# A change to a kernel

A Trainium2 kernel in raw Bass. Each change is traced through the code before it is run; then its result is given, and at the end why.

## The inputs

From the reference program:

~~~python
D_MODEL = 2048
BATCH = 1
SEQ = 256
DEPTH = 2
N_A_LAYERS = max(DEPTH // 2, 1)
N_B_LAYERS = DEPTH - N_A_LAYERS
SSM_EXPAND = 2
D_INNER = SSM_EXPAND * D_MODEL
SSM_HEAD_DIM = 64
SSM_HEADS = D_INNER // SSM_HEAD_DIM
SSM_GROUPS = 8
D_STATE = 128
D_CONV = 4
CHUNK = 128
GN = SSM_GROUPS * D_STATE
CONV_DIM = D_INNER + 2 * GN
D_IN_PROJ = D_INNER + CONV_DIM + SSM_HEADS
ATT_HEAD_DIM = 64
ATT_HEADS = D_MODEL // ATT_HEAD_DIM
KV_HEADS = 4
Q_PER_KV = ATT_HEADS // KV_HEADS
Q_WIDTH = ATT_HEADS * ATT_HEAD_DIM
KV_WIDTH = KV_HEADS * ATT_HEAD_DIM
WINDOW = 128
ROT_DIM = ATT_HEAD_DIM // 4
ROPE_THETA = 500000.0
ALPHA = (2.0 * DEPTH) ** 0.25
BETA = (8.0 * DEPTH) ** -0.25
EPS = 1e-5
DEPTH_2 = 1
N_MIXERS = 2
GRID_W = 64
NA_HEADS = 16
NA_HEAD_DIM = D_MODEL // NA_HEADS
WIN_H = 8
WIN_W = 16
ML_PROJ_FACTOR = 2
ML_INNER = ML_PROJ_FACTOR * D_MODEL
ML_HEADS = 4
ML_HEAD_DIM = ML_INNER // ML_HEADS
ML_QKV_BLOCK = 4
ML_CONV_K = 4
ML_CHUNK = 64
MLP_HIDDEN = 4 * D_MODEL
def setup_inputs(seed=0):
    out = dict(first_inputs(seed))
    for name, value in second_inputs(seed + 1).items():
        if name != "x":
            out[name + "_2"] = value
    return out
def setup_inputs(seed=0):
    import zlib
    import numpy as np
    out = dict(_drawn_inputs(seed))
    spreads = {}
    factors = {'a_conv_b': 5.252,
     'a_norm_w': 7.383,
     'kv_b': 8.0,
     'b_q_bias': 8.0,
     'b_sinks': 8.0,
     'norm_mix_2': 7.775,
     'norm_mlp_2': 9.415,
     'na_q_gain_2': 8.0,
     'na_k_gain_2': 8.0,
     'na_rel_bias_2': 2.903}
    for name, (base, spread) in spreads.items():
        noise = np.random.default_rng([zlib.crc32(name.encode()), seed]).standard_normal(out[name].shape)
        drawn = base * np.exp(spread * noise) if base else spread * noise
        out[name] = __import__('jax').numpy.asarray(drawn.astype(out[name].dtype))
    for name, factor in factors.items():
        out[name] = (out[name] * factor).astype(out[name].dtype)
    return out
~~~

## The kernel

This version passes the check below. Parts that the changes do not touch are left out, as marked.

~~~python
import numpy as np
import concourse.bass as bass
from concourse import mybir
from concourse.alu_op_type import AluOpType as ALU
from contextlib import ExitStack
F32 = mybir.dt.float32
F32R = mybir.dt.float32r
I32 = mybir.dt.int32
ACT = mybir.ActivationFunctionType
AX = mybir.AxisListType
P = 128
T = 256
D = 2048
# ... lines 14 to 32 left out
    before = np.where(i[None, :] <= i[:, None], 0.0, NEG)
# ... lines 34 to 45 left out
class Unit:
    def __init__(self, stage, n, src, first, nk, feat=False, apart=None):
        self.stage, self.n, self.src, self.first, self.nk, self.feat, self.apart = stage, n, src, first, nk, feat, apart
        self.rows = 4 if feat else 2
        self.tiles = nk // self.rows
def plan():
    units, slots = [], []
    def unit(*args, **kw):
# ... lines 54 to 61 left out
    def features(stage, n, src):
        return unit(stage, n, src, 4 * n, 16, feat=True)
    for g in range(GROUPS):
# ... lines 65 to 70 left out
        slots.extend(unit("z", g, "w_z", 8 * g, 16))
    held_back(*[unit("ao", n, "w_ao", 16 * n, 32, apart="end" if n == 3 else None) for n in range(4)])
    slots.extend(unit("kv", 0, "w_kv", 0, 16, apart="start"))
    for n in range(4):
        slots.extend(unit("q", n, "w_bi", 8 * n, 16))
    for n in range(8):
        slots.extend(features("gate", n, "w_gate"))
    held_back(*[unit("bo", n, "w_bo", 8 * n, 16, apart="end" if n == 3 else None) for n in range(4)])
    for n in range(3):
        slots.extend(unit("v2", n, "w_qkv", 8 * n, 16, apart=None if n else "start"))
    for n in range(4):
        slots.extend(unit("k2", n, "w_qkv", 32 + 16 * n, 16))
        slots.extend(unit("q2", n, "w_qkv", 40 + 16 * n, 16))
    slots.extend(unit("v2", 3, "w_qkv", 24, 16))
    held_back(*[unit("o", n, "w_o", 8 * n, 16) for n in range(4)])
    for half in range(2):
        for n in range(8):
            slots.extend(unit("w1", 8 * half + n, "w_1", 8 * (8 * half + n), 16))
        held_back(*[unit("w2", 4 * half + n, "w_2", 64 * half + 16 * n, 32, apart="end" if half and n == 3 else None) for n in range(4)])
    visits = []
    i = 0
    while i < len(slots):
        u, j = slots[i]
        n = units[u].tiles
        for _ in range(PAUSES.get((units[u].stage, units[u].n, j), 0)):
# ... lines 96 to 98 left out
        if units[u].feat:
            if i == 0:
                products = [(i, h, b, p) for h in range(4) for p in range(3) for b in range(2)]
            else:
                products = [(i, 4 * j + h, b, p) for p in ((3, 2) if j % 2 == 0 or i < 8 else (2, 3)) for h in range(4) for b in range(2)]
            visits.append((i, None, products))
# ... lines 105 to 115 left out
        elif units[u].apart == "end" and j == n - NH:
            for t in range(2):
                for m in range(NH):
                    split = t and m == NH - 1 and units[u].stage == "w2"
                    products = [(a, k, t, 10 + 3 * half + p) for half in range(2) for a, k, _, p in some(t, range(3), m)] if split else some(t, range(3), m)
                    visits.append((i + m * t, i + NH + 1 + (t and m > NH - 3), products))
# ... lines 122 to 128 left out
def marks(units, slots, visits):
    last = {}
    for v, (_, _, products) in enumerate(visits):
        for m, (i, k, t, p) in enumerate(products):
            u = slots[i][0]
            last["used", i] = v, m
            last["end", u, t] = v, m
            if 10 <= p < 13:
                last["half"] = v, m
    used, end, count, where = {}, {}, {}, {}
    for n, at in enumerate(sorted(set(last.values()))):
        count[at] = n + 1
    for key, at in last.items():
# ... lines 142 to 149 left out
def feed(slots, visits):
    n = len(slots)
    out = [([], [], []) for _ in visits]
# ... lines 153 to 155 left out
    on = {"fetched": 1, "high": 1, "low": 1}
    def advance(orders, done, reach, limit=None):
# ... lines 158 to 177 left out
    for orders, (i, limit, _) in zip(out, visits):
# ... lines 179 to 181 left out
UNITS, SLOTS, VISITS = plan()
MARK, USED, END, AT, HALF = marks(UNITS, SLOTS, VISITS)
FEED = feed(SLOTS, VISITS)
INDEX = {(x.stage, x.n): u for u, x in enumerate(UNITS)}
ASIDE = [SLOTS.index((INDEX[stage, 0], 2)) for stage in ("kv", "v2")]
ORDER = [(g, n) for g in range(GROUPS) for n in ("B", "C", "x0", "x1", "x2", "x3")]
def ended(stage, n, half=1):
    return AT[INDEX[stage, n], half]
# ... lines 190 to 196 left out
TURNED = turned_tiles()
TURNED_AT = {(k, t): n + 1 for n, (ks, ts) in enumerate(TURNED) for k in ks for t in ts}
SEMS = ("act", "dve",
        "second", "high", "low", "aside", "weights", "x_high", "x_low",
# ... lines 201 to 204 left out
        "xres", "x1_out", "x1_in", "gb", "kvb", "res", "centred", "ln_ps", "ln_ev", "ln_high", "ln_low", "affine", "cols", "pos", "rope",
        "kv", "krows", "kt_ps", "kt", "qb0", "qb1", "qadd", "roped", "qt_ps", "qt", "sc_ps", "sm", "es", "e_es", "ex", "pn", "p_turned", "p_stored0", "p_stored1", "p_loaded0", "p_loaded1", "o_ps", "ot",
        "gpart", "gsum", "g_tanh", "g_z", "g_high", "g_low",
        "squares", "r1", "r2", "v2", "zeros", "bias0", "bias1", "hsq", "hr", "hn", "kq_ps", "kq_t", "k_turned", "k_stored", "k_loaded", "s2_ps", "s2", "nm2", "ex2", "pn2", "p2_ps", "p2", "edges", "o2_ps",
        "o_high", "o_low", "x3r", "x3_scaled", "x3_ps", "x3_high", "x3_low",
        "relu", "h_turned", "h_stored", "h_loaded", "h_high", "h_low", "w2r", "out")
class Waits:
    def __init__(self, eng, own=None):
        self.eng, self.mine, self.seen, self.told = eng, own, {}, 0
    def wait_ge(self, sem, n):
        if self.seen.get(sem.name, 0) < n:
            self.eng.wait_ge(sem, n)
            self.seen[sem.name] = n
    def own(self, instruction):
        instruction.then_inc(self.mine, 1)
        self.told += 1
        return self.told
# ... lines 222 to 237 left out
def build(nc, a):
    ctx = ExitStack()
    with ctx:
        S = {name: ctx.enter_context(nc.semaphore("s_" + name)) for name in SEMS}
# ... lines 242 to 255 left out
        ps = ctx.enter_context(nc.psum_tensor("ps", [P, 8, 512], F32))
# ... lines 257 to 263 left out
        RES = KEEP + 6400
# ... lines 265 to 273 left out
        res = Region(RES, 16384)("res", [P, 2, D])
# ... lines 275 to 285 left out
        sums = rest("sums", [P, 2, 2, T])
# ... lines 287 to 330 left out
        p_squares = [Region(YT + at, 3072)(f"p_squares{i}", [P, 768]) for i, at in enumerate((12288, 28672))]
# ... lines 332 to 351 left out
        area = Region(REST, 12288)
        x3_squares = Region(area.at, 4096)("x3_squares", [P, 1024])
        x3_rows = [Region(area.at + 4096 + 4096 * n, 4096)(f"x3_rows{n}", [P, 4, 256]) for n in range(2)]
        x3_way = nc.dram_tensor("x3_way", [BY_DRAM, P, 1024], F32).ap()
        rl = area("rl", [P, 2, 512])
        h_squares = area("h_squares", [P, 1024])
        h_rows = area("h_rows", [P, 4, 256])
        h_way = nc.dram_tensor("h_way", [16, P, 1024], F32).ap()
        def C(name):
            o, n = CST[name]
            return cst[:, o:o + n]
        def R(name, i=0, rows=P):
            o = PAR[name][0] + i
            return par[0:rows, o:o + 1]
        def by_tok(ap):
            return ap.rearrange("p (t h) -> p t h", t=2)
        ident = C("ident")
        dt_tok = by_tok(small[:, 0:128])
        stats = small[:, 0:48].rearrange("p (t c s) -> p t c s", t=2, c=4)
        mv = small[:, 48:52].rearrange("p (t s) -> p t s", t=2)
        rs, lt1, lt2, var = ([small[:, 52 + 2 * i + t:53 + 2 * i + t] for t in range(2)] for i in range(4))
        sqs = small[:, 64:72].rearrange("p (t c) -> p t c", t=2)
        r1, r1m, rt1, rt2, rms = (small[:, 72 + 2 * i:74 + 2 * i] for i in range(5))
        gqk = small[:, 82:83]
        hs, hx, ht1, ht2, hr = (small[:, 84 + 8 * i:92 + 8 * i] for i in range(5))
        al = small[0:64, 128:129]
        r2 = small[:, 130:132]
        ms, st1, st2, rr = (small[:, 136 + 2 * i:138 + 2 * i] for i in range(4))
        cos, sin = (by_tok(small[:, 160 + 16 * i:176 + 16 * i]) for i in range(2))
        pos = small[:, 192:194].bitcast(I32)
        posf = small[:, 194:196]
        gm, bm = small[:, 196:212], small[:, 212:228]
        def banks(u):
            return (0, 1) if u % 2 == 0 else (2, 3)
        def main_and_rest(u):
            b = banks(u)[0]
            return ps[:, b:b + 2, 0:T], ps[:, b:b + 2, T:2 * T]
        def place(g, n):
            if n[0] == "x":
                return xs[g % 2][:, int(n[1]), :]
            return bc[g % 2][:, "BC".index(n), :]
        def taps(g, n):
            blk = 4 * g + int(n[1]) if n[0] == "x" else 32 + 8 * "BC".index(n) + g
            return [cwb[:, blk * 4 + k:blk * 4 + k + 1] for k in range(4)], cwb[:, 192 + blk:193 + blk]
        blocks_of = [ORDER[2 * n:2 * n + 2] for n in range(24)]
        def gate_of(g):
            return xs[(g + 1) % 2][:, :, :].rearrange("p (t j) a -> p t (j a)", t=2)
        def square_of(j):
            return dec[:, :, :].rearrange("p h t -> p (h t)")[:, T * (j - 1):T * j]
        def made_at(g, n):
            return ORDER.index((g, n)) + 1
        def halves(i):
            return [slice(0, 512), slice(512, 1024)] if i == 0 else [slice(0, 1024)]
        def high_at(i, k=1):
            return i + 2 if i or k else 1
        def in_reach(i):
            return sm2[:, i, :].rearrange("p (t z) -> p t z", t=2)
        def by_columns(z):
            return z.rearrange("p k (r c) -> p k c r", r=4)
        def in_columns(z):
            return z.rearrange("p k (c r) -> p k c r", r=4)
        def x3_columns(z, n, t):
            return z[:, 4 * n:4 * n + 4, t * P:t * P + P].rearrange("p k (i b) -> p k i b", i=4)
        def x3_turned_rows(n, t):
            return x3_rows[n % 2][:, :, :].rearrange("p i (k t b) -> p t k i b", k=4, t=2)[:, t]
        def hidden_columns(z, U):
            return z[:, 4 * (U % 8):4 * (U % 8) + 4, :].rearrange("p k (t i b) -> p (k t) i b", t=2, i=4)
        def chunk(k):
            return 1 + k // 4 if k else 0
        def quad_spans():
            return (0, slice(0, P)), (1, slice(P, 384))
# ... lines 423 to 432 left out
        def sync_program(eng):
            w = Waits(eng)
            side = Side()
            def fetch(kind, i, n):
                if kind == "x":
                    k = slice(i, i + n)
# ... lines 439 to 441 left out
                if i >= NL:
                    w.wait_ge(S["weights"], USED[i - NL])
                u, j = SLOTS[i]
                eng.dma_start(raw[:, i % NL, c], a[UNITS[u].src][UNITS[u].first + j, :, c]).then_inc(S["second"] if n else s_raw[i % NL], 16)
            def store(n, t):
                c = slice(512 * n, 512 * n + 512)
                w.wait_ge(S["w2r"], 2 * (4 + n) + t + 1)
                eng.dma_start(a["out"][0, :, c].rearrange("(r c) d -> c r d", r=4)[32 * t:32 * t + 32], res[:, t, c]).then_inc(S["out"], 16)
                yield
            def store_last():
                for half in range(2):
                    c = slice(1536 + 256 * half, 1792 + 256 * half)
                    w.wait_ge(S["w2r"], 16 + half)
                    eng.dma_start(a["out"][0, :, c].rearrange("(r c) d -> c r d", r=4)[32:64], res[:, 1, c]).then_inc(S["out"], 16)
# ... lines 456 to 487 left out
            for U in range(16):
                side.at(ended("w1", U) + 4, turned_hidden(U))
            for n in range(4):
                for t in range(2 if n < 3 else 1):
                    side.at(ended("w2", 4 + n, t) + (n < 3), store(n, t))
# ... lines 493 to 496 left out
            side.at(ended("w2", 7, 1), store_last())
            for v, orders in enumerate(FEED):
# ... lines 499 to 505 left out
            side.rest(len(VISITS) - 1)
            w.wait_ge(S["out"], 9 * 16)
        def gpsimd_program(eng):
            w = Waits(eng)
            def lows_aside(layer):
# ... lines 511 to 513 left out
                for n in range(3):
                    at = 11 * layer + n
                    ks, _ = TURNED[n]
                    o = slice(ks[0], ks[-1] + 1), slice(0, P)
# ... lines 518 to 544 left out
            eng.dma_start(res[:, :, :], a["x"]).then_inc(S["xres"], 16)
            w.wait_ge(S["y_low"], 32)
            for n, name in enumerate(("ln_g", "ln_b")):
# ... lines 548 to 556 left out
            for n in range(4):
                c = slice(512 * n, 512 * n + 512)
                for row in range(2):
                    eng.dma_start(x1_way[:, c].rearrange("(c t r) d -> r c t d", t=2, r=2)[row], res[64 * row:64 * row + 64, :, c]).then_inc(S["x1_out"], 16)
                w.wait_ge(S["x1_out"], 32 * (n + 1))
                eng.dma_start(res[:, :, c], x1_way[:, c].rearrange("(t p) d -> p t d", t=2)).then_inc(S["x1_in"], 16)
                w.wait_ge(S["x1_in"], 16 * (n + 1))
            w.wait_ge(S["ot"], 8)
            for n, name in enumerate(("ln_g", "ln_b")):
# ... lines 566 to 581 left out
        def scalar_program(eng):
# ... lines 583 to 589 left out
            def high(kind, i, n):
                if kind == "x":
                    k = slice(i, i + n)
# ... lines 593 to 597 left out
                if i >= NH:
                    w.wait_ge(S["weights"], USED[i - NH])
                copy(whi[:, i % NH, c], raw[:, i % NL, c]).then_inc(S["high"], 1)
            def time_steps():
# ... lines 602 to 610 left out
                act(ACT.Exp, al, R("alog", rows=64)).then_inc(S["dt_al"], 1)
            def copy_others(u, out, columns=False):
                w.wait_ge(S["weights"], END[u, 0])
                w.wait_ge(S["weights"], END[u, 1])
# ... lines 615 to 618 left out
            def in_proj(n):
# ... lines 620 to 624 left out
                for b, (g, x) in enumerate(blocks_of[n]):
# ... lines 626 to 634 left out
                for b, x in enumerate(blocks_of[n]):
# ... lines 636 to 638 left out
            def gate_values(g):
# ... lines 640 to 642 left out
                for t in range(2):
                    w.wait_ge(S["weights"], END[u, t])
                    act(ACT.Tanh, gate_of(g)[:, t, :], ps[:, banks(u)[t], :], scale=0.5).then_inc(S["z_tanh"], 1)
# ... lines 646 to 672 left out
            def turned(layer, n):
# ... lines 674 to 676 left out
                buf, bank = lnt[:, at % 4, :], ps[:, 4 + at % 4, :]
# ... lines 678 to 683 left out
                for j, k in enumerate(ks):
                    scale, shift = (R("g0", k), R("b0", k)) if layer == 0 else (gm[:, k:k + 1], bm[:, k:k + 1])
                    last = act(ACT.Identity, buf[:, j * width:j * width + width], bank[:, j * width:j * width + width], scale=scale, bias=shift)
                last.then_inc(S["ln_ev"], 1)
# ... lines 688 to 690 left out
            def square(c):
                for t in range(2):
                    m = 2 * c + t
                    w.wait_ge(S["squares"], m)
                    act(ACT.Square, junk[:, :], res[:, t, 512 * (c % 4):512 * (c % 4) + 512], accum_out=sqs[:, t, c % 4:c % 4 + 1]).then_inc(S["squares"], 1)
# ... lines 696 to 748 left out
            def values(n):
                u = INDEX["v2", n]
                w.wait_ge(S["r1"], 1)
                for t in range(2):
                    w.wait_ge(S["weights"], END[u, t])
                    act(ACT.Identity, v2[:, t, 512 * n:512 * n + 512], ps[:, banks(u)[t], :], scale=r1[:, t:t + 1]).then_inc(S["v2"], 1)
                yield
            def head_norm(m):
# ... lines 757 to 759 left out
                for t in range(2):
                    for h in range(4):
                        c = 4 * t + h
                        w.wait_ge(S["weights"], END[u, t])
                        w.wait_ge(S["hsq"], 8 * m + c)
                        act(ACT.Square, junk[:, 0:P], ps[:, banks(u)[t], h * P:h * P + P], accum_out=hs[:, c:c + 1]).then_inc(S["hsq"], 1)
# ... lines 766 to 771 left out
                for t in range(2):
                    for h in range(4):
                        c = 4 * t + h
                        act(ACT.Identity, kq[:, m % 2, t, h * P:h * P + P], ps[:, banks(u)[t], h * P:h * P + P], scale=hr[:, c:c + 1]).then_inc(S["hn"], 1)
# ... lines 776 to 786 left out
            def near(n):
# ... lines 788 to 805 left out
                def part(m):
                    k = 4 * n + m
                    w.wait_ge(S["o2_ps"], 4 * n + m + 2)
                    both, hi, _ = parts_of_o(k)
# ... lines 810 to 835 left out
            def hidden(U):
                u = INDEX["w1", U]
                yield
                w.wait_ge(S["h_turned"], U)
                for t in range(2):
                    w.wait_ge(S["weights"], END[u, t])
                    act(ACT.Relu, rl[:, t, :], ps[:, banks(u)[t], :]).then_inc(S["relu"], 1)
                yield 9
                if U >= 8:
                    w.wait_ge(S["weights"], END[INDEX["w2", 3], 1])
# ... lines 846 to 870 left out
            for U in range(16):
                side.at(ended("w1", U), hidden(U))
            for n in range(4):
                side.at(ended("w1", 2 + n) + 5, third_squares(n))
            for v, orders in enumerate(FEED):
# ... lines 876 to 878 left out
            side.rest(len(VISITS) - 1)
        def vector_program(eng):
# ... lines 881 to 889 left out
            def stt(out, x, s, op, y, op2):
                return eng.scalar_tensor_tensor(out, x, s, y, op, op2)
            def low(kind, i, n):
                if kind == "x":
                    k = slice(i, i + n)
# ... lines 895 to 897 left out
                c = slice(512, 1024) if i in ASIDE else halves(i)[n or 0]
# ... lines 899 to 906 left out
            def better(out, t1, t2, q):
# ... lines 908 to 912 left out
                return stt(out, t1, 1.5, ALU.add, out, ALU.mult)
            def time_steps():
# ... lines 915 to 920 left out
                ts(x, ps[0:64, 7, 0:T], R("dtb", rows=64), ALU.add).then_inc(S["dt_raw"], 1)
# ... lines 922 to 938 left out
                for n in range(7, 0, -1):
                    w.wait_ge(mine, q)
                    q = own(stt(p, p, 1.0 / (2 * n + 1), ALU.add, s2, ALU.mult))
# ... lines 942 to 944 left out
                q = own(stt(p, p, 1.0, ALU.add, s, ALU.mult))
                w.wait_ge(mine, q)
                stt(dt, p, 2.0, ALU.mult, mx, ALU.add).then_inc(S["dt"], 1)
# ... lines 948 to 962 left out
            def rope_tables():
# ... lines 964 to 987 left out
                for part, c in ((kh, cs[0]), (kh, cs[1]), (kl, cs[0]), (kh, cs[2]), (kl, cs[1]), (kl, cs[2]), (kh, cs[3])):
                    w.wait_ge(mine, q)
                    q = own(stt(r, part, -c, ALU.mult, x, ALU.add))
# ... lines 991 to 1002 left out
                for n in (13, 11, 9, 7, 5, 3):
                    w.wait_ge(mine, qs)
                    qs = own(stt(sn, sn, (-1.0) ** ((n - 1) // 2) / fact[n], ALU.add, h2, ALU.mult))
                    w.wait_ge(mine, qc)
                    qc = own(stt(cn, cn, (-1.0) ** ((n + 1) // 2) / fact[n + 1], ALU.add, h2, ALU.mult))
                yield
                w.wait_ge(mine, qs)
                qs = own(stt(sn, sn, 1.0, ALU.add, r, ALU.mult))
                w.wait_ge(mine, qc)
                qc = own(stt(cn, cn, -0.5, ALU.add, h2, ALU.mult))
# ... lines 1013 to 1015 left out
                q = own(stt(sin.rearrange("p t f -> p (t f)"), sn, 2.0, ALU.mult, cn, ALU.mult))
# ... lines 1017 to 1037 left out
            def in_proj(n):
# ... lines 1039 to 1042 left out
                last = {}
                for s in (1, 2, 3):
                    for b in range(2):
                        t, _ = taps(*blocks_of[n][b])
# ... lines 1047 to 1049 left out
                        w.wait_ge(mine, last.get(b, 0))
                        i = stt(z[:, s:T], sums[:, n % 2, b, 0:T - s], t[3 - s], ALU.mult, z[:, s:T], ALU.add)
                        if s == 3:
                            i.then_inc(S["conv"], 1)
                        else:
                            last[b] = own(i)
# ... lines 1056 to 1058 left out
                for b, x in enumerate(blocks_of[n]):
# ... lines 1060 to 1062 left out
                    stt(z, th[:, b, :], 1.0, ALU.add, z, ALU.mult).then_inc(S["made"], 1)
            def scan(g):
# ... lines 1065 to 1094 left out
                for j in range(4):
                    stt(y2[:, j, :], X[:, j, :], R("d", 4 * g + j), ALU.mult, ps[:, 4 + j // 2, (j % 2) * T:(j % 2) * T + T], ALU.add).then_inc(S["ysum"], 1)
# ... lines 1097 to 1122 left out
                for j in range(4):
# ... lines 1124 to 1126 left out
                    stt(y2[:, j, :], y2[:, j, :], cwb[:, 272 + 4 * g + j:273 + 4 * g + j], ALU.mult, ps[:, 7, 0:T], ALU.mult).then_inc(S["yn"], 1)
# ... lines 1128 to 1136 left out
            def gate_values(g):
# ... lines 1138 to 1140 left out
                for t in range(2):
                    w.wait_ge(S["z_tanh"], 2 * g + t + 1)
                    stt(z[:, t, :], z[:, t, :], 1.0, ALU.add, ps[:, banks(u)[t], :], ALU.mult).then_inc(S["z_made"], 1)
# ... lines 1144 to 1149 left out
            def residual(layer, n, t):
                c = slice(512 * n, 512 * n + 512)
# ... lines 1152 to 1156 left out
                w.wait_ge(S["weights"], END[u, t])
                stt(res[:, t, c], res[:, t, c], ALPHA, ALU.mult, ps[:, banks(u)[t], :], ALU.add).then_inc(S["res"], 1)
                w.wait_ge(S["res"], 8 * layer + 2 * n + t + 1)
                return own(eng.bn_stats(stats[:, t, n, :], res[:, t, c]))
# ... lines 1161 to 1176 left out
            def centre(c, t, q):
                r = slice(512 * c, 512 * c + 512)
                w.wait_ge(mine, q)
                ts2(res[:, t, r], res[:, t, r], mv[:, t, 0:1], ALU.subtract, rs[t], ALU.mult).then_inc(S["centred"], 1)
            def ln_low(layer, n):
                at = 11 * layer + n
                ks, tiles = TURNED[n]
                o = slice(ks[0], ks[-1] + 1), slice(tiles[0] * P, tiles[-1] * P + P)
# ... lines 1185 to 1193 left out
            def layer_norm(layer):
# ... lines 1195 to 1216 left out
                for c in range(4):
                    r = slice(512 * c, 512 * c + 512)
# ... lines 1219 to 1221 left out
                    for t in range(2):
                        w.wait_ge(S["centred"], 8 * layer + 8)
                        qs.append(own(tt(ALU.mult, res[:, t, r], res[:, t, r], lngb[:, 0, r])))
                    for t in range(2):
                        w.wait_ge(mine, qs[t])
                        tt(ALU.add, res[:, t, r], res[:, t, r], lngb[:, 1, r]).then_inc(S["affine"], 1)
# ... lines 1228 to 1233 left out
            def scale_of_x2():
# ... lines 1235 to 1239 left out
                stt(r1m, r1, 1.0 / P, ALU.mult, r1, ALU.mult).then_inc(S["r1"], 1)
                stt(gqk, R("qg"), 128.0 ** -0.5, ALU.mult, R("kg"), ALU.mult).then_inc(S["r1"], 1)
                yield
            def scale_of_x3():
                yield 2
                q = guess(r2, rms, rt1, rt2, mean_square(16))
                yield
                q = own(better(r2, rt1, rt2, q))
                yield
                q = own(better(r2, rt1, rt2, q))
                q = own(better(r2, rt1, rt2, q))
                w.wait_ge(mine, q)
                tt(ALU.mult, r2, r2, r2).then_inc(S["r2"], 1)
            def keys():
# ... lines 1254 to 1257 left out
                for t in range(2):
                    b = banks(u)[t]
                    w.wait_ge(S["weights"], END[u, t])
# ... lines 1261 to 1267 left out
            def queries(g):
# ... lines 1269 to 1272 left out
                for t in range(2):
                    w.wait_ge(S["weights"], END[u, t])
                    tt(ALU.add, qt[:, t, :], ps[:, banks(u)[t], :], qb[:, g % 2, :]).then_inc(S["qadd"], 1)
# ... lines 1276 to 1278 left out
            def quad(Q):
# ... lines 1280 to 1301 left out
                for pr in range(2):
                    c = slice(2 * pr, 2 * pr + 2)
# ... lines 1304 to 1319 left out
            def gates(n):
# ... lines 1321 to 1327 left out
                q = own(stt(gz, gate[:, n % 2, 1, :], 1.0, ALU.add, gz, ALU.mult))
                w.wait_ge(mine, q)
                w.wait_ge(S["ot"], n + 1)
                stt(gz, gz, 0.5, ALU.mult, ot[:, k:k + 2, :].rearrange("p k t -> p (k t)"), ALU.mult).then_inc(S["g_z"], 1)
# ... lines 1332 to 1403 left out
            def into_x(n):
                u = INDEX["o", n]
                c = slice(512 * n, 512 * n + 512)
                yield
                for t in range(2):
                    w.wait_ge(S["affine"], 8 + 2 * n + t + 1)
                    w.wait_ge(S["squares"], 2 * n + t + 1)
                    w.wait_ge(S["weights"], END[u, t])
                    tt(ALU.add, res[:, t, c], res[:, t, c], ps[:, banks(u)[t], :]).then_inc(S["x3r"], 1)
                if n < BY_DRAM:
# ... lines 1414 to 1417 left out
                    eng.transpose(x3_squares[:, :].rearrange("p (c j t b) -> p t j c b", c=4, j=4, t=2),
                                  res[:, :, c].rearrange("p t (j c a) -> p t j c a", j=4, c=4)).then_inc(S["row_turned"], 1)
# ... lines 1420 to 1430 left out
                for half in range(2):
                    for i in range(2):
                        k = 4 * n + 2 * half + i
                        w.wait_ge(S["x3_high"], 4 * n + 2 * half + 2)
                        stt(xlo[:, k, :], ps[:, 4 + (2 * n + half) % 4, i * T:i * T + T], R("mlp", k), ALU.mult,
                            xhi[:, k, :].bitcast(F32), ALU.subtract).then_inc(S["x3_low"], 1)
            def hidden(U):
                yield 2
                w.wait_ge(S["relu"], 2 * U + 2)
                x = rl[:, :, :].rearrange("p t f -> p (t f)")
                q = own(tt(ALU.mult, x, x, x))
                w.wait_ge(mine, q)
                w.wait_ge(S["h_stored"], 16 * U)
                eng.transpose(h_squares[:, :].rearrange("p (c j t b) -> p t j c b", c=4, j=4, t=2),
                              rl[:, :, :].rearrange("p t (j c a) -> p t j c a", j=4, c=4)).then_inc(S["h_turned"], 1)
                yield 9
                w.wait_ge(S["h_loaded"], 64 * (U + 1))
                w.wait_ge(S["h_high"], U + 1)
                tt(ALU.subtract, hidden_columns(hlo, U), h_rows[:, :, :].rearrange("p i (m b) -> p m i b", m=8),
                   hidden_columns(hhi, U).bitcast(F32)).then_inc(S["h_low"], 1)
            def out_of(n, *tiles):
                u = INDEX["w2", n]
                c = slice(512 * (n % 4), 512 * (n % 4) + 512)
                if n < 7:
                    yield
                for t in tiles:
                    w.wait_ge(S["r2"], 1)
                    if n % 4 < BY_DRAM:
                        w.wait_ge(S["row_turned"], GROUPS + n % 4 + 1)
                    else:
                        w.wait_ge(S["x3_ps"], 2 * (n % 4 - BY_DRAM) + 2)
                    w.wait_ge(S["w2r"], 2 * (n - 4) + t + 1)
                    w.wait_ge(S["x3r"], 2 * (n % 4) + t + 1)
                    w.wait_ge(S["squares"], 8 + 2 * (n % 4) + t + 1)
                    w.wait_ge(S["weights"], END[u, t])
                    stt(res[:, t, c], ps[:, banks(u)[t], :], r2[:, t:t + 1], ALU.mult, res[:, t, c], ALU.add).then_inc(S["w2r"], 1)
                yield
            def out_last():
                w.wait_ge(S["weights"], HALF)
                stt(res[:, 1, 1536:2048], ps[:, banks(INDEX["w2", 7])[1], :], r2[:, 1:2], ALU.mult, res[:, 1, 1536:2048], ALU.add).then_inc(S["w2r"], 1)
                w.wait_ge(S["w2r"], 16)
                w.wait_ge(S["weights"], END[INDEX["w2", 7], 1])
                stt(res[:, 1, 1792:2048], ps[:, 4, 0:256], r2[:, 1:2], ALU.mult, res[:, 1, 1792:2048], ALU.add).then_inc(S["w2r"], 1)
                yield
            scaled = {}
            side.at(9, time_steps())
            side.at(19, rope_tables())
            for n in range(24):
                side.at(ended("in", n), in_proj(n))
            for g in range(GROUPS):
                side.at(scan_at(g), scan(g))
                side.at(ended("z", g), gate_values(g))
            for layer, stage in enumerate(("ao", "bo")):
                for n in range(3):
                    side.at(ended(stage, n), add_done(layer, n))
                side.at(ended(stage, 3, 0), layer_norm_first(layer))
                side.at(ended(stage, 3), layer_norm(layer))
            side.at(ended("kv", 0), keys())
            for g in range(4):
                side.at(ended("q", g), queries(g))
            for Q in range(8):
                side.at(quad_at(Q), quad(Q))
            for n in range(8):
                side.at(ended("gate", n), gates(n))
            side.at(quad_at(7) + 5, second_norm_columns())
            side.at(ended("bo", 3) + 17, scale_of_x2())
            for n in range(4):
                side.at(ended("k2", n), head_norm(2 * n))
                side.at(ended("k2", n) + 7, turned_keys(n))
# ... lines 1500 to 1503 left out
            side.at(ended("w1", 6), scale_of_x3())
            for U in range(16):
                side.at(ended("w1", U), hidden(U))
            for n in range(8):
                if n < 7:
                    side.at(ended("w2", n), out_of(n, 0, 1))
                else:
                    side.at(ended("w2", n, 0), out_of(n, 0))
                    side.at(ended("w2", n, 1), out_last())
            for v, orders in enumerate(FEED):
# ... lines 1514 to 1519 left out
            side.rest(len(VISITS) - 1)
        def tensor_program(eng):
            w = Waits(eng)
            side = Side()
            def mul(out, x, y, start=True, stop=True):
                return eng.matmul(out, x, y, start=start, stop=stop, skip_group_check=True)
            def flip(out, x):
                return eng.transpose(out, x, ident if x.shape[0] == P else cst[0:x.shape[0], 0:x.shape[0]])
            def wait_for_banks(u):
                if u < 2:
                    return
                x = UNITS[u - 2]
                n = x.n
                if x.stage == "in":
                    w.wait_ge(S["sum"], n + 1)
                elif x.stage == "z":
                    w.wait_ge(S["z_made"], 2 * n + 2)
                elif x.stage in ("ao", "bo"):
                    w.wait_ge(S["res"], 8 * (x.stage == "bo") + 2 * n + 2)
                elif x.stage == "kv":
                    w.wait_ge(S["kv"], 4)
                elif x.stage == "q":
                    w.wait_ge(S["qadd"], 2 * n + 2)
                elif x.stage == "gate":
                    w.wait_ge(S["gsum"], n + 1)
                elif x.stage == "v2":
                    w.wait_ge(S["v2"], 2 * n + 2)
                elif x.stage in ("k2", "q2"):
                    w.wait_ge(S["hn"], 16 * n + 8 + 8 * (x.stage == "q2"))
                elif x.stage == "o":
                    w.wait_ge(S["x3r"], 2 * n + 2)
                elif x.stage == "w1":
                    w.wait_ge(S["relu"], 2 * n + 2)
                else:
                    w.wait_ge(S["w2r"], 2 * n + 2)
            def factor(x, k, tiles, part):
                high = part == 0
                if x.stage in ("in", "z"):
                    w.wait_ge(S["x_high" if high else "x_low"], chunk(k) + 1)
                    return (xhi, xlo)[part]
                if x.stage == "ao":
                    w.wait_ge(S["y_high" if high else "y_low"], k + 1)
                    return (yhi, ylo)[part]
                if x.stage in ("kv", "q", "gate", "v2", "k2", "q2"):
                    at = max(TURNED_AT[k, t] for t in tiles)
                    w.wait_ge(S["ln_high" if high else "ln_low"], at + (11 if x.stage in ("v2", "k2", "q2") else 0))
                    return (xhi, xlo)[part]
                if x.stage == "bo":
                    w.wait_ge(S["g_high" if high else "g_low"], k // 2 + 1)
                    return (ghi, glo)[part]
                if x.stage == "o":
                    w.wait_ge(S["o_high" if high else "o_low"], k // 2 + 1)
                    return (ohi, olo)[part]
                if x.stage == "w1":
                    w.wait_ge(S["x3_high" if high else "x3_low"], k // 4 * 4 + 4 if k < 4 * BY_DRAM else k + 1)
                    return (xhi, xlo)[part]
                w.wait_ge(S["h_high" if high else "h_low"], 8 * (x.n // 4) + k // 4 + 1)
                return (hhi, hlo)[part]
            def weight(i, k, part):
                rows = UNITS[SLOTS[i][0]].rows
                c = slice(k % rows * (1024 // rows), (k % rows + 1) * (1024 // rows))
                if part == 0:
                    w.wait_ge(S["high"], high_at(i, c.start // 512))
                elif i in ASIDE and c.start == 0:
                    w.wait_ge(S["aside"], ASIDE.index(i) + 1)
                else:
                    w.wait_ge(S["low"], high_at(i, c.start // 512))
                return whi[:, i % NH, c] if part == 0 else wlo[:, i % NL, c]
            opened = set()
            def product(v, m, i, k, x, p):
                u = SLOTS[i][0]
                unit = UNITS[u]
                if u not in opened:
                    wait_for_banks(u)
                    opened.add(u)
                last = k == unit.nk - 1 and p == (3 if unit.feat and i >= 8 else 2 if p < 10 else 15 if p > 12 else 12)
                if unit.feat:
                    left = weight(i, k, p == 2)[:, x * P:x * P + P]
                    bank = ps[:, banks(u)[x], :]
                    if p == 3:
                        factor(unit, k, (0, 1), 0)
                        factor(unit, k, (0, 1), 1)
                        q = mul(bank, left, xhl[:, k, :, :].rearrange("p s t -> p (s t)"), start=k == 0, stop=False)
                    else:
                        right = factor(unit, k, (0, 1), p == 1)[:, k, :]
                        q = mul(bank[:, 0:T] if p == 0 else bank[:, T:2 * T], left, right, start=k == 0 and p == 0, stop=last)
                else:
                    part = p if p < 10 else (p - 10) % 3
                    c = slice(0, 512) if p < 10 else slice(0, 256) if p < 13 else slice(256, 512)
                    left = factor(unit, k, (x,), part == 2)
                    right = weight(i, k, part == 1)
                    bank = ps[:, 4, 0:256] if p > 12 else ps[:, banks(u)[x], c]
                    q = mul(bank, left[:, k, x * P:x * P + P], right[:, c], start=(u, x) not in opened or p == 13 and k == unit.nk - 2, stop=last)
# ... lines 1613 to 1618 stand in the diff
                for k in range(16):
                    mul(ps[:, 7, 0:T], wdhl[:, k, :, :].rearrange("p s h -> p (s h)"), xhi[:, k, :], start=k == 0, stop=False)
                    q = mul(ps[0:64, 7, 0:T], wdhl[:, k, 0, :], xlo[:, k, :], start=False, stop=k == 15)
                q.then_inc(S["dt_in"], 1)
                yield 8
                dt = d64[7]
                w.wait_ge(S["cst"], 16)
                w.wait_ge(S["dt_raw"], 2)
                w.wait_ge(S["dt"], 2)
                for t in range(2):
                    flip(ps[:, 7, t * 64:t * 64 + 64], dt[:, t * P:t * P + P])
                flip(ps[:, 7, P:P + 64], acol[:, :]).then_inc(S["dt_t"], 1)
                yield 2
                tri = cst[:, 128:256]
                w.wait_ge(S["da"], 1)
                w.wait_ge(S["ones"], 1)
                for t in range(2):
                    mul(ps[0:64, 7, t * P:t * P + P], da_tok[:, t, :], tri)
                    mul(ps[:, 7, T + t * 64:T + t * 64 + 64], tri, da_tok[:, t, :])
                mul(ps[:, 7, T + 128:T + 192], ones[:, :], da_tok[:, 0, :]).then_inc(S["cum_ps"], 1)
            def scan(g):
                Bm, Cm = bc[g % 2][:, 0, :], bc[g % 2][:, 1, :]
                w.wait_ge(S["made"], made_at(g, "C"))
                w.wait_ge(S["ysum"], 4 * (g - 1) + 2)
                mul(ps[:, 4, 0:T], Bm[:, 0:P], Cm)
                mul(ps[:, 4, T:384], Bm[:, P:T], Cm[:, P:T]).then_inc(S["cb_ps"], 1)
                yield 12
                for j in range(4):
                    c = (j % 2) * T
                    if j < 2:
                        w.wait_ge(S["cb"], g + 1)
# ... lines 1650 to 1652 left out
                    for i in range(2):
                        h = 2 * j + i
                        w.wait_ge(S["mm"], 8 * g + h + 1)
                        mul(ps[64 * i:64 * i + 64, 4 + j // 2, c:c + T], xc[:, 0, 64 * h:64 * h + 64], cum[:, h, 0:T], stop=False)
                    for i in range(2):
                        h = 2 * j + i
                        q = mul(ps[64 * i:64 * i + 64, 4 + j // 2, c + P:c + T], xc[:, 1, 64 * h:64 * h + 64], cum[:, h, T:384], start=False)
# ... lines 1660 to 1664 left out
                for t in range(2):
                    q = mul(ps[:, 7, T + t:T + t + 1], ssum[:, t * P:t * P + P], ones[:, 0:1])
# ... lines 1667 to 1673 left out
            def turned(layer, n):
# ... lines 1675 to 1680 left out
                for j, k in enumerate(ks):
                    for t in tiles:
                        c = j * width + (t - tiles[0]) * P
                        q = flip(ps[:, 4 + at % 4, c:c + P], res[:, t, k * P:k * P + P])
# ... lines 1685 to 1717 left out
            def quad(Q):
# ... lines 1719 to 1725 left out
                for pr in range(2):
                    h = 2 * (Q % 2) + pr
                    for t, n in ((0, P), (1, T)):
                        for i in range(2):
                            r = slice(64 * i, 64 * i + 64)
                            q = mul(ps[:, quad_bank(2 * pr + i), t * P:t * P + n], qT[r, h, t * P:t * P + P], kt[r, g, 0:n])
# ... lines 1732 to 1737 left out
                for pr in range(2):
                    w.wait_ge(S[f"p_loaded{pr}"], 64 * (Q + 1))
                    for i in range(2):
                        o = ps[64 * i:64 * i + 64, 4, pr * T:pr * T + T]
                        mul(o, vt[:, 0, g * 64:g * 64 + 64], queries_of_keys(pr, i, 0, 1), stop=False)
                        q = mul(o[:, P:T], vt[:, 1, g * 64:g * 64 + 64], queries_of_keys(pr, i, 2), start=False)
# ... lines 1744 to 1753 left out
            def near(n):
                yield 10
                for h in range(4):
# ... lines 1757 to 1759 left out
                    for t in range(2):
                        q = mul(ps[:, 4 + h, t * KEYS:t * KEYS + KEYS], qT2[:, h, t * P:t * P + P], kT2[:, h, t * (T - KEYS):t * (T - KEYS) + KEYS])
# ... lines 1762 to 1775 left out
                for pr in range(2):
# ... lines 1777 to 1779 left out
                    for m in (2 * pr, 2 * pr + 1):
                        H = 4 * n + m
                        w.wait_ge(S["edges"], H + 1)
                        o = ps[:, 6 + pr, (m % 2) * T:(m % 2) * T + T]
                        mul(o[:, 0:KEYS], v2[:, 0, H * P:H * P + P], pt2[:, m, 0:KEYS], stop=False)
                        q = mul(o[:, T - KEYS:T], v2[:, 1, H * P:H * P + P], pt2[:, m, KEYS:2 * KEYS], start=False)
                        q.then_inc(S["o2_ps"], 1)
                    yield
            def into_x(n):
                yield 3
                w.wait_ge(S["x3r"], 2 * n + 2)
                for half in range(2):
                    w.wait_ge(S["x3_low"], 2 * (2 * n + half) - 6)
                    for i in range(2):
                        k = 4 * n + 2 * half + i
                        for t in range(2):
                            q = flip(ps[:, 4 + (2 * n + half) % 4, i * T + t * P:i * T + t * P + P], res[:, t, k * P:k * P + P])
                    q.then_inc(S["x3_ps"], 1)
            w.wait_ge(S["ones"], 1)
            for _ in range(9):
                mul(ps[:, 7, 0:P], ones[:, :], ones[:, :])
            side.at(11, time_steps())
            for g in range(GROUPS):
                side.at(scan_at(g), scan(g))
            side.at(ended("ao", 3, 0), layer_norm(0))
            side.at(ended("kv", 0), keys())
            for g in range(4):
                side.at(quad_at(2 * g) - 2, queries(g))
            for Q in range(8):
                side.at(quad_at(Q), quad(Q))
            side.at(ended("bo", 3, 0), layer_norm(1))
            for n in range(4):
                side.at(ended("q2", n), head_norm(n))
                side.at(ended("q2", n), near(n))
# ... lines 1814 to 1821 stand in the diff
        @block.sync
        def _(eng):
            sync_program(eng)
        @block.scalar
        def _(eng):
            scalar_program(eng)
        @block.vector
        def _(eng):
            vector_program(eng)
        @block.gpsimd
        def _(eng):
            gpsimd_program(eng)
        @block.tensor
        def _(eng):
            tensor_program(eng)
def tiles(w, cols=512):
    k, n = w.shape
    deep = 1024 // cols
    t = w.reshape(k // (deep * P), deep, P, n // cols, cols).transpose(3, 0, 2, 1, 4)
    return np.ascontiguousarray(t).reshape(-1, P, 1024)
def features(v):
    v = np.asarray(v)
    t = v.reshape(v.shape[:-1] + (-1, P))
    return np.moveaxis(t, (-1, -2), (0, 1))
def lay_out(x, positions, ln_g, ln_b, a_w_in, a_conv_w, a_conv_b, a_dt_bias, a_log, a_d, a_norm_w, a_w_out, kv_w, kv_b, b_w_in, b_q_bias, b_sinks, b_w_out,
            norm_mix_2, norm_mlp_2, na_w_qkv_2, na_q_gain_2, na_k_gain_2, na_rel_bias_2, na_w_o_2, mlp_w1_2, mlp_w2_2, **rest):
    f = np.float32
    d = {}
    x = np.asarray(x)[0]
    d["xt"] = np.ascontiguousarray(x.reshape(T, 16, P).transpose(2, 1, 0))
    d["x"] = np.ascontiguousarray(x.reshape(2, P, D).transpose(1, 0, 2))
# ... lines 1853 to 1860 left out
    def put(name, v, rows=P):
        o, n = PAR[name]
        p[0:rows, o:o + n] = np.asarray(v).reshape(rows, n)
# ... lines 1864 to 1900 left out
    half, c, row, key_c, key_row = np.meshgrid(np.arange(2), np.arange(32), np.arange(4), np.arange(SPAN), np.arange(4), indexing="ij")
# ... lines 1902 to 1917 left out
~~~

## The check

Each version is built for the chip and then run in the instruction-level simulator with its race detector on. The run must end, and the outputs must be finite and agree with the reference within bounds. A version can fail by a data race, a semaphore race, a deadlock, NaN or inf, wrong values, a read of memory that it has not written, or a refusal by the build. The simulator fills memory that was never written with NaN and refuses most reads of bytes that still belong to an earlier tile. The race detector takes semaphore waits and drains, with what follows from them, as order. Queue order serves between TensorE's matmuls and transposes, except in the row-tile case below; on another engine it does not order a compute instruction's write after an earlier compute instruction's read, whatever the distance. It also counts as data races, when nothing orders them, two engines on one PSUM bank and 32-partition quadrant, reads included; two matmuls from different row tiles of one tiling mode into one bank and quadrant; and two Pool instructions in which different Q7 cores both read or both write the same 16 partitions, the cores being counted from each operand's start partition. A wait on an engine's compute instruction covers its earlier compute instructions. Most reads of SBUF or PSUM bytes last written under another tensor's name are refused, padding included.

## Change 1, to the kernel above

~~~diff
--- before.py
+++ after.py
@@ -1613,6 +1613,28 @@
                     opened.add((u, x))
                 if (v, m) in MARK:
                     q.then_inc(S["weights"], 1)
+            def by_halves_of_rows(products):
+                unit = UNITS[SLOTS[products[0][0]][0]] if products else None
+                return unit is not None and unit.stage in ("w1", "w2") and len(products) == 12
+            def both_tokens(v, m):
+                i, k, _, p = VISITS[v][2][m]
+                u = SLOTS[i][0]
+                unit = UNITS[u]
+                new = u not in opened
+                if new:
+                    wait_for_banks(u)
+                    opened.add(u)
+                last = k == unit.nk - 1 and p == 2
+                left = [factor(unit, k, (t,), p == 2) for t in range(2)]
+                right = weight(i, k, p == 1)
+                for n, t, half in ((0, 0, 0), (0, 1, 1), (1, 1, 0), (1, 0, 1)):
+                    rows = slice(64 * half, 64 * half + 64)
+                    q = mul(ps[:, banks(u)[t], :], left[t][rows, k, t * P:t * P + P], right[rows, :], start=new and n == 0, stop=last and n == 1)
+                for t in range(2):
+                    opened.add((u, t))
+                told = ((v, m) in MARK) + ((v, m + 3) in MARK)
+                if told:
+                    q.then_inc(S["weights"], told)
             def time_steps():
                 w.wait_ge(S["wd_low"], 1)
                 w.wait_ge(S["x_low"], 5)
@@ -1814,8 +1836,12 @@
             for n in range(BY_DRAM, 4):
                 side.at(ended("o", n), into_x(n))
             for v, (_, _, products) in enumerate(VISITS):
-                for m, (i, k, x, p) in enumerate(products):
-                    product(v, m, i, k, x, p)
+                if by_halves_of_rows(products):
+                    for m in (0, 1, 2, 6, 7, 8):
+                        both_tokens(v, m)
+                else:
+                    for m, (i, k, x, p) in enumerate(products):
+                        product(v, m, i, k, x, p)
                 side.turn(v)
             side.rest(len(VISITS) - 1)
         block = ctx.enter_context(nc.Block())
~~~

### Trace

1. The diff, hunk by hunk.
 - Hunk 1 adds `by_halves_of_rows`, which selects visits of stages `w1` and `w2` that hold exactly 12 products.
 - Hunk 1 also adds `both_tokens`. It reads `left[t][rows, k, ...]` and `right[rows, :]` over 64 partitions, writes `ps[:, banks(u)[t], :]`, and increments `S["weights"]` by 0, 1 or 2.
 - Hunk 2 replaces the product loop for selected visits by six calls, m = 0, 1, 2, 6, 7, 8. Other visits keep `product`.

2. Which visits are selected? A `w1` unit has `nk` 16 and `rows` 2, so one slot holds two k rows. With two tokens and three parts, that gives 2 x 2 x 3 = 12 products. The lines that build an ordinary visit are left out. The six indices, with `m + 3` as partner, fit the order k, token, part: entries 0..2 are token 0 and 3..5 are token 1 of the same k. The stage test and the length therefore fit ordinary visits of both stages, and `w1` units come first.

3. Are the operands legal? `left[t]` is `xhi` or `xlo` in `w1` and `hhi` or `hlo` in `w2`. The slice is rows 0..63 or 64..127 with 128 columns. `right` is a slice of `whi` or `wlo` with the same rows and 512 columns. Both operands start at partition 0 or at 64, and these are permitted row tile starts. The output is 128 partitions by 512 fp32, which is one full 2 KiB bank. Bytes and names are those that `product` already reads, and `factor` and `weight` issue their waits before the four matmuls. Operand shapes and sources raise nothing.

4. Do two half contractions sum to the full one? The list is (n, t, half) = (0,0,0), (0,1,1), (1,1,0), (1,0,1). Token 0 gets half 0 then half 1, and token 1 gets half 1 then half 0. On the first call of a unit, `start=new and n == 0` is true for the first write of each bank, and the second write has start False. On later calls all four have start False. If the writes landed in issue order, each bank would hold the complete sum of each call's two halves. The arithmetic of a call's split is right under that condition.

5. Is that condition met? Take `w1` unit 0, with its banks called A = `banks(u)[0]` and B = `banks(u)[1]`. The four instructions are:
 - M1: rows 0..63 into A;
 - M2: rows 64..127 into B;
 - M3: rows 0..63 into B;
 - M4: rows 64..127 into A.
 M1 with M2 are different row tiles in different banks, and M3 with M4 likewise. M2 with M3 are different row tiles, both writing bank B over partitions 0..127, hence all four quadrants. M1 with M4 are the same case in bank A.

6. Does anything stand between M2 and M3? The loop body holds only `q = mul(...)`, and `mul` is a bare `eng.matmul`. No `w.wait_ge` occurs inside the loop, no semaphore is incremented by M2, and no drain is issued. Only queue order is left. The check states that queue order serves between TensorE instructions except across row tiles. The Trainium skill's page "PSUM — Partial Sum Buffer" says that different row tiles cannot access one PSUM bank at the same time, that software must synchronise them, and that two such writes were measured to raise a collision error. The "TensorE: Matmul & The Clock Gate" page says matmuls complete in program order, yet it also shows different row tiles running concurrently about 4 ns apart. Completion order therefore does not keep the streams from overlapping in one bank. The pair M2, M3 is an unordered pair.

7. Do neighbouring calls add more pairs? M4 of call m = 0 is rows 64..127 into A, and M1 of call m = 1 is rows 0..63 into A. In `w1` the only things between them are waits of `factor` and `weight` on conversions made by other engines. The previous high-part wait is already covered by `w.seen` where the value is unchanged. None of these waits refers to the completion of M4. This is the same fault repeated at call boundaries, on each k and each selected visit.

8. Does existing code give a contrast? In `quad`, `r = slice(64 * i, 64 * i + 64)` also splits rows, but the output is `ps[:, quad_bank(2 * pr + i), ...]`, whose argument differs with i. The definition of `quad_bank` is left out, so nothing is claimed from it. The new code plainly reuses `banks(u)[t]` for both halves.

9. Are the increments counted right? Marks for an ordinary last visit fall at m = 8 for token 0 and m = 11 for token 1 and for `used`. At m = 8, `told` is 1 + 1 = 2, placed on M4. Thresholds `END[u, 0]` and `END[u, 1]` are both reached there. The count of `S["weights"]` stays equal to the numbers in `marks`. Signalling token 0 later only delays its readers. The count closes.

10. Is any unsuitable visit selected? With `split`, unit `w2` 7 builds `(a, k, t, 10 + 3 * half + p)` for two halves of one token. If `some` gives two k rows by three parts, that is 6 per half and 12 in all, so the test accepts it. `both_tokens` would then see p of 10 and above, take the high part everywhere, write both tokens, and never write `ps[:, 4, 0:256]`, which `out_last` reads. The body of `some` is left out, so this stays likely rather than proven. It would give bad output values, and it sits in the very last visit.

11. Weighing. The row tile conflict of steps 5 to 7 needs no particular schedule. It arises in the first selected `w1` visit, long before the last `w2` visit of step 10. No added wait or semaphore separates M2 from M3. The forecast is that the race detector reports two matmuls from different row tiles in one PSUM bank and quadrant.

Verdict before the run: it fails with a data race (chance of passing: 3 in 100).

### Result

The version failed with a data race.

~~~text
PsumBankConflict: PSUM bank conflict (core 0): PE WRITE(ps) and the earlier PE WRITE(ps) both use PSUM bank 3, partitions 0-31, and nothing orders them: the earlier instruction is PE instruction #6579 and engine PE is only synchronized with PE instructions through #6529. PSUM collision: two Tensor Engine matmuls from different row tiles (stationary operands at SBUF partitions 64 and 0, tiling mode 64x128) write the same PSUM bank quadrant (partitions 0-127 and 0-127) without ordering. The PE array runs different row tiles of one tiling mode concurrently; on trn2 this is NRT error 1004 (PSUM_COLLISION) at 4 or more fp32 columns per matmul and silently wrong sums at 1-2 columns.
Prior Instruction I-18215 :  PE Matmult out=[dt.float32@ps_set+1536:[[4096, 128], [1, 512]]] in=[dt.float32r@whi_49_set+328704:[[5120, 64], [1, 512]], dt.float32r@xhl_52_set+524416:[[8192, 64], [1, 128]]] start_tensor_calc=True stop_tensor_calc=False tile_size=(64, 128) tile_position=(64, 0) 
Current Instruction I-18216 :  PE Matmult out=[dt.float32@ps_set+1536:[[4096, 128], [1, 512]]] in=[dt.float32r@whi_49_set+1024:[[5120, 64], [1, 512]], dt.float32r@xhl_52_set+128:[[8192, 64], [1, 128]]] start_tensor_calc=False stop_tensor_calc=False tile_size=(64, 128) tile_position=(0, 0) 
~~~

## Trying a fix

Steps 5 to 7 found this. The message's pair writes bank 3, first from SBUF partition 64, then from 0: M2 and M3. One completion must separate each call's pairs; alternating halves keeps boundaries on one row tile per bank. Step 10's likely misselected visit is excluded too.

~~~diff
--- before.py
+++ after.py
@@ -208,5 +208,5 @@
         "squares", "r1", "r2", "v2", "zeros", "bias0", "bias1", "hsq", "hr", "hn", "kq_ps", "kq_t", "k_turned", "k_stored", "k_loaded", "s2_ps", "s2", "nm2", "ex2", "pn2", "p2_ps", "p2", "edges", "o2_ps",
         "o_high", "o_low", "x3r", "x3_scaled", "x3_ps", "x3_high", "x3_low",
-        "relu", "h_turned", "h_stored", "h_loaded", "h_high", "h_low", "w2r", "out")
+        "relu", "h_turned", "h_stored", "h_loaded", "h_high", "h_low", "w2r", "out", "halves")
 class Waits:
     def __init__(self, eng, own=None):
@@ -1520,5 +1520,5 @@
             side.rest(len(VISITS) - 1)
         def tensor_program(eng):
-            w = Waits(eng)
+            w = Waits(eng, S["halves"])
             side = Side()
             def mul(out, x, y, start=True, stop=True):
@@ -1616,5 +1616,5 @@
             def by_halves_of_rows(products):
                 unit = UNITS[SLOTS[products[0][0]][0]] if products else None
-                return unit is not None and unit.stage in ("w1", "w2") and len(products) == 12
+                return unit is not None and unit.stage in ("w1", "w2") and len(products) == 12 and products[0][3] < 10
             def both_tokens(v, m):
                 i, k, _, p = VISITS[v][2][m]
@@ -1628,5 +1628,8 @@
                 left = [factor(unit, k, (t,), p == 2) for t in range(2)]
                 right = weight(i, k, p == 1)
-                for n, t, half in ((0, 0, 0), (0, 1, 1), (1, 1, 0), (1, 0, 1)):
+                f = w.told % 2
+                for n, t, half in ((0, 0, f), (0, 1, 1 - f), (1, 1, f), (1, 0, 1 - f)):
+                    if n and t:
+                        w.wait_ge(w.mine, w.own(q))
                     rows = slice(64 * half, 64 * half + 64)
                     q = mul(ps[:, banks(u)[t], :], left[t][rows, k, t * P:t * P + P], right[rows, :], start=new and n == 0, stop=last and n == 1)
~~~

The increment on M2 covers M1 and every earlier call, so M3 and M4 may change row tiles. The next call starts each bank on the tile that wrote it last, and six calls a visit restore the parity. The wait follows its increment, so it cannot deadlock. Risks are the semaphore total, the two-count increment on M4 and the left-out product order, on which the selected indices rest. These weigh less than the closed race. Chance of passing: 79 in 100.

The patched version failed with a data race.

~~~text
PsumBankConflict: PSUM bank conflict (core 0): DVE READ(ps) and the earlier PE WRITE(ps) both use PSUM bank 2, partitions 0-31, and nothing orders them: the earlier instruction is PE instruction #8830 and engine DVE is only synchronized with PE instructions through #8829. Two engines may not access one 2048-byte PSUM bank within the same 32-partition quadrant at the same time, reads included and whether or not their bytes overlap (here partitions 0-127 on PE and 0-127 on DVE): the bank is one single-ported RAM per partition and the hardware does not arbitrate. On trn2 the NEFF runs to completion and NRT reports TRAINIUM_NC_ERROR_TYPE_PSUM_COLLISION (NRT_EXEC_COMPLETED_WITH_ERR, code 1004), a colliding read can return corrupted data and a colliding Activation or DVE write is mostly dropped; measured for every pairing of a PE write, an Activation read or write and a DVE read or write in one block, clean across quadrants and across banks. Order the two with a semaphore wait, or put them on different banks. (neuron-cc's scheduler fences such pairs, in a pass concourse does not run; Tile 
~~~

### A second try, on top of the first

The row tile conflict is gone; another fault shows. PE instruction #8830 writes bank 2, and the DVE read is synchronised only through #8829. Bank 2 is token 0's bank of an odd unit, and of the late stages only "w2" is read there by DVE, in `out_of`. Its wait is `END[u, 0]`. A likely left-out visit lists all of token 0 first, so its mark stands at m = 5. Call m = 2 then signals it on M4, and call m = 6 begins with M1 into the same bank; it would also repeat one k. The change's length test admits such a visit. Selection must check that entries m and m + 3 are one product for tokens 0 and 1; others keep `product`. The double increment goes too: each token's mark sits on its own last matmul.

~~~diff
--- before.py
+++ after.py
@@ -1616,5 +1616,7 @@
             def by_halves_of_rows(products):
                 unit = UNITS[SLOTS[products[0][0]][0]] if products else None
-                return unit is not None and unit.stage in ("w1", "w2") and len(products) == 12 and products[0][3] < 10
+                if unit is None or unit.stage not in ("w1", "w2") or len(products) != 12 or products[0][3] >= 10:
+                    return False
+                return all(products[m][2] == 0 and products[m + 3] == (products[m][0], products[m][1], 1, products[m][3]) for m in (0, 1, 2, 6, 7, 8))
             def both_tokens(v, m):
                 i, k, _, p = VISITS[v][2][m]
@@ -1629,14 +1631,13 @@
                 right = weight(i, k, p == 1)
                 f = w.told % 2
-                for n, t, half in ((0, 0, f), (0, 1, 1 - f), (1, 1, f), (1, 0, 1 - f)):
-                    if n and t:
+                for n, t, half in ((0, 0, f), (0, 1, 1 - f), (1, 0, 1 - f), (1, 1, f)):
+                    if n and not t:
                         w.wait_ge(w.mine, w.own(q))
                     rows = slice(64 * half, 64 * half + 64)
                     q = mul(ps[:, banks(u)[t], :], left[t][rows, k, t * P:t * P + P], right[rows, :], start=new and n == 0, stop=last and n == 1)
+                    if n and (v, m + 3 * t) in MARK:
+                        q.then_inc(S["weights"], 1)
                 for t in range(2):
                     opened.add((u, t))
-                told = ((v, m) in MARK) + ((v, m + 3) in MARK)
-                if told:
-                    q.then_inc(S["weights"], told)
             def time_steps():
                 w.wait_ge(S["wd_low"], 1)
~~~

A selected visit now holds six true pairs, so no write to a token's bank follows its mark, and every mark raises the count by one. Both tokens still end each call on the tile that the next call starts with, and M2's increment still separates the pairs. The new risk is a mix of full-row and half-row matmuls within one unit, which are different tiling modes, and the left-out visit order remains a guess. That keeps real doubt. Chance of passing: 77 in 100.

The patched version passed the check.

The run confirms the patch as a whole, not on a chip. It cures the row tile conflict and keeps `both_tokens`, giving up the overlap of M2 with M3 and the visits refused. No run tested the `p` guard, the order test or the moved marks alone. The left-out visit order was guessed, so neither how many visits are still selected nor whether any are is shown. "only "w2" is read there by DVE" is false: `into_x` adds stage `o` from `banks(u)[t]` too.

## Why change 1 failed

The deciding rule is in the check and on the Trainium skill's PSUM page: matmuls from different row tiles of one tiling mode must not write one bank and quadrant unordered, and queue order does not serve. Before the change, `product` gave each matmul of `w1` and `w2` all 128 rows, so there was no second row tile to conflict with.

The second run gives another rule: an engine's read of a bank must be ordered against every matmul that writes the same bank and quadrant, and a read of the finished sum needs a wait that covers the last of them. `marks` numbers the end of a token by its last entry in the visit list. `both_tokens` reorders that list, so the mark must sit on the last matmul that really writes the token's bank, or on a later one. Before the change, `product` issued the entries in list order, and the mark was on the last by construction. The double increment alone does not explain the message: it sat on M4, the last matmul of its call, so a wait for either count covered the whole call. A token-first visit fits: M4 of call m = 2 raises the count as #8829, and M1 of call m = 6 writes token 0's bank as #8830. This stays an inference, since the lines that order the visits are left out and one try changed both.

The row tile fault is expected to show on a chip as well: the PSUM page reports error 1004 measured at 4 or more fp32 columns per matmul, and here there are 512. This kernel itself was not run on a chip.

The trace in hindsight. The forecast was right. Steps 5 and 6 decided it, and they hold: the reported pair is M2 and M3, and start True then False agrees with step 4. Step 2 (visit order), step 9 (the body of `marks`) and step 10 (`some`) rest partly on left-out lines. Step 9 concluded "The count closes"; the second run shows that a reader was not ordered after the last write of its bank, so the signalling was not sound for each unit. The total may still close; what does not hold in every case is its sentence "Signalling token 0 later only delays its readers", since by the inference above a token-first visit signals token 0 before the last write of its bank. Step 2 took one order for ordinary visits and drew from it that the stage and length test fits, which is the likely weak point. The pairs of step 7 and the M1 with M4 pair were not reported, since the run stopped at the first conflict. The possible fault of step 10 was not reached; the patched version excludes it by `products[0][3] >= 10`.

To carry over. When a change splits a matmul's contraction into row tiles, list the bank and quadrants of each tile's output. Two different row tiles of one tiling mode may not write the same one unless a wait that covers the first's completion, or a drain, lies between them; issue order alone does not serve. When it also reorders the products, check that each completion mark sits on the last matmul of the sum its reader waits for, or on a later one, and that no unordered write to that bank and quadrant follows.
